# A change to a kernel

A Trainium2 kernel in Tile. Each change is traced through the code before it is run; then its result is given, and at the end why.

## The inputs

From the reference program:

~~~python
D_MODEL = 2048
BATCH = 1
SEQ = 256
DEPTH = 1
DEC_BATCH = 1
DEC_SEQ = 32
PAST_LEN = 128
CHUNK = 64
A_DK = 128
A_DV = 128
A_W = D_MODEL // 2
A_HEADS = A_W // A_DK
B_W = D_MODEL // 2
B_HEADDIM = 64
B_HEADS = B_W // B_HEADDIM
B_GROUPS = 2
B_DSTATE = 128
CONV_W = 4
B_CONV_DIM = B_W + 2 * B_GROUPS * B_DSTATE
C_W = D_MODEL // 2
C_GROUPS = 4
CMLP_CHUNK = 128
N_BRANCH = 3
D_FF = 4 * D_MODEL
IN_SIZES = (A_W, A_W, A_W, A_W, B_W, B_CONV_DIM, B_HEADS, C_W, C_W, N_BRANCH * D_MODEL)
IN_TOTAL = 4 * A_W + B_W + B_CONV_DIM + B_HEADS + 2 * C_W + N_BRANCH * D_MODEL
NORM_EPS = 1e-6
LB_FLOOR = 1e-30
kernel_name = 'hybrid_hgrn2_ssd_gmlp_stream_step'
~~~

The reference program's inputs, by name, type and shape:

~~~text
x_prompt: float32 [1, 256, 2048]
x_sample: float32 [1, 32, 2048]
state_hgrn: float32 [1, 1, 8, 128, 128]
state_ssm: float32 [1, 1, 16, 64, 128]
state_conv: float32 [1, 1, 3, 1536]
c_prompt: float32 [1, 2048]
c_sample: float32 [1, 2048]
norm1_g: float32 [1, 2048]
norm2_g: float32 [1, 2048]
w_mod: float32 [1, 2048, 12288]
b_mod: float32 [1, 12288]
w_in: float32 [1, 2048, 14864]
hgrn_lb: float32 [1, 1024]
hgrn_onorm_g: float32 [1, 1024]
ssm_conv_w: float32 [1, 4, 1536]
ssm_conv_b: float32 [1, 1536]
ssm_dt_bias: float32 [1, 16]
ssm_a_log: float32 [1, 16]
ssm_d: float32 [1, 16]
ssm_onorm_g: float32 [1, 1024]
cmlp_ln_g: float32 [1, 1024]
cmlp_ln_b: float32 [1, 1024]
cmlp_ws: float32 [1, 4, 128, 128]
cmlp_bs: float32 [1, 4, 128]
w_branch: float32 [1, 3072, 2048]
w_out: float32 [1, 2048, 2048]
w_up: float32 [1, 2048, 8192]
w_down: float32 [1, 8192, 2048]
final_g: float32 [2048]
~~~

## The kernel

This version passes the check below.

~~~python
from contextlib import ExitStack
from itertools import chain
import concourse.bass as bass
import concourse.tile as tile
from concourse import mybir
from concourse.masks import make_identity
from concourse._compat import with_exitstack
F32 = mybir.dt.float32
F32R = mybir.dt.float32r
U8 = mybir.dt.uint8
AF = mybir.ActivationFunctionType
ALU = mybir.AluOpType
PSUM = bass.MemoryType.PSUM
P = 128
D = 2048
NB = D // P
SEQ, DEC = 256, 32
T = SEQ + DEC
TX = T + 2
CH = ((0, 128), (128, 128), (256, 32))
SEGS = ((0, SEQ, 0), (SEQ, DEC, 1))
AH = 8
BH, BP, BG = 16, 64, 2
CVB = 12
DFF = 8192
EPS = 1e-6
LN2_50 = 34.657359027997264
COL_Q, COL_F, COL_I, COL_G = 0, 1024, 2048, 3072
COL_Z, COL_XBC, COL_DT = 4096, 5120, 6656
COL_U, COL_V, COL_GATE = 6672, 7696, 8720
@with_exitstack
def tile_step(ctx, tc, io, outs):
    nc = tc.nc
    V, S, G, TE = nc.vector, nc.scalar, nc.gpsimd, nc.tensor
    const = ctx.enter_context(tc.tile_pool(name="const", bufs=1))
    wpool = ctx.enter_context(tc.tile_pool(name="wpool", bufs=3))
    hpool = ctx.enter_context(tc.tile_pool(name="hpool", bufs=3 * NB))
    pmain = ctx.enter_context(tc.tile_pool(name="pmain", bufs=4, space=PSUM))
    paux = ctx.enter_context(tc.tile_pool(name="paux", bufs=2, space=PSUM))
    PRIO = 2500
    MTAG = ("raw", 5)
    MOD_PARTS = (2, 4, 3, 5)
    RA, RB, RC = 0.46, 0.46, 0.25
    MODR = 1.5
    RAW, WHI, WLO = 5, 3, 3
    EVB = 6
    EVP = 1500
    uid = [0]
    def nm(s):
        uid[0] += 1
        return f"{s}_{uid[0]}"
    def aux():
        return paux.tile([P, 512], F32, tag="aux", name=nm("aux"))
    mctx = ctx.enter_context(ExitStack())
    mconst = mctx.enter_context(tc.tile_pool(name="mconst", bufs=1))
    blk = mctx.enter_context(tc.tile_pool(name="blk", bufs=33))
    tmp = mctx.enter_context(tc.tile_pool(name="tmp", bufs=8))
    sml = mctx.enter_context(tc.tile_pool(name="sml", bufs=2))
    def bt(name, n=T):
        return blk.tile([P, n], F32, tag="blk", name=nm(name))
    def ht(name, dt=F32R):
        return hpool.tile([P, TX], dt, tag="h", name=nm(name))
    def tt(name, n=T):
        return tmp.tile([P, n], F32, tag="tmp", name=nm(name), padded_shape=[P, 296])
    def et(name):
        return tmp.tile([P, T], F32, tag="ev", name=nm(name), padded_shape=[P, 296], bufs=EVB)
    def t3(name):
        return blk.tile([P, 3, P], F32, tag="t3", name=nm(name), bufs=12)
    def t1(name):
        return sml.tile([P, P], F32, tag="t1", name=nm(name), bufs=6)
    ident = const.tile([P, P], F32, name="ident")
    make_identity(nc, ident)
    ones = const.tile([P, P], F32, name="ones")
    G.memset(ones, 1.0)
    eps_c = const.tile([P, 1], F32, name="eps_c")
    G.memset(eps_c, EPS)
    triu = const.tile([P, P], F32, name="triu")
    G.affine_select(out=triu, in_=ones, pattern=[[1, P]], compare_op=ALU.is_ge,
                    fill=0.0, base=0, channel_multiplier=-1)
    rst = const.tile([P, TX], F32, name="rst")
    G.memset(rst, 1.0)
    for c0, _ in CH:
        G.memset(rst[:, c0:c0 + 1], 0.0)
    selm = const.tile([P, 2], F32, name="selm")
    V.tensor_copy(out=selm, in_=ident[:, 0:2])
    for q in range(1, 4):
        V.tensor_add(out=selm, in0=selm, in1=ident[:, 32 * q:32 * q + 2])
    lv_masks = {}
    def level_mask(pool, L):
        m = t1("lvm")
        if L == 1:
            V.tensor_copy(out=m, in_=ident)
        else:
            h = L // 2
            n = P // L
            G.memset(m, 1.0)
            if n > 1:
                G.affine_select(out=m, in_=m, pattern=[[-L, n], [0, L]], compare_op=ALU.is_ge,
                                fill=0.0, base=0, channel_multiplier=1)
            G.affine_select(out=m, in_=m, pattern=[[L, n], [0, L]] if n > 1 else [[0, L]], compare_op=ALU.is_ge,
                            fill=0.0, base=h - 1, channel_multiplier=-1)
            G.affine_select(out=m, in_=m, pattern=[[0, n], [1, L]] if n > 1 else [[1, L]], compare_op=ALU.is_ge,
                            fill=0.0, base=-h, channel_multiplier=0)
        mu = pool.tile([P, P], U8, name=f"lvm{L}")
        V.tensor_copy(out=mu, in_=m)
        lv_masks[L] = mu
    crow = t1("crow")[0:32]
    with tc.high_priority(offset=2 * PRIO):
        nc.sync.dma_start(out=crow[0:16], in_=io["c_prompt"].rearrange("o (k p) -> (o k) p", p=P))
        nc.sync.dma_start(out=crow[16:32], in_=io["c_sample"].rearrange("o (k p) -> (o k) p", p=P))
    cT = const.tile([P, NB, 32], F32, name="cT")
    V.memset(cT, 0.0)
    with tc.high_priority(offset=2 * PRIO):
        ps = aux()
        TE.transpose(ps[:, 0:32], crow, ident[0:32, 0:32])
        S.activation(out=cT[:, :, 0:2].rearrange("p k s -> p s k"),
                     in_=ps[:, 0:32].rearrange("p (s k) -> p s k", s=2), func=AF.Silu)
    xrow = {}
    def load_x(engines, small):
        for i in range(6):
            w = min(3, NB - 3 * i) * P
            for c, (t0, n) in enumerate(CH[:2]):
                xrow[c, i] = t3("xt").rearrange("p a b -> p (a b)")[:, 0:w]
                engines[i // 3].dma_start(out=xrow[c, i], in_=io["x_prompt"][0, t0:t0 + n, i * 3 * P:i * 3 * P + w])
        for i in range(8):
            xrow[2, i] = small("xs", 2 * P)[0:DEC]
            G.dma_start(out=xrow[2, i], in_=io["x_sample"][0, :, i * 2 * P:(i + 1) * 2 * P])
    def transpose_x(j):
        ps = aux()
        for c, (t0, n) in enumerate(CH):
            i, k = divmod(j, 2 if c == 2 else 3)
            TE.transpose(ps[:, t0:t0 + n], xrow[c, i][:, k * P:(k + 1) * P], ident[0:n, 0:n])
        return ps
    with tc.high_priority(offset=2 * PRIO):
        load_x((S, nc.sync), bt)
    off = {}
    lists = ([("b_mod", 96), ("norm1_g", 16), ("norm2_g", 16)],
             [("hgrn_lb", 8), ("hgrn_onorm_g", 8), ("ssm_conv_w", 48), ("ssm_conv_b", 12), ("ssm_onorm_g", 8),
              ("cmlp_ln_g", 8), ("cmlp_ln_b", 8), ("final_g", 16)])
    pcols = []
    def load_params(i):
        tot = sum(n for _, n in lists[i])
        rows = t1("prow")[0:tot]
        r = 0
        for name, n in lists[i]:
            ap = io[name]
            if name == "ssm_conv_w":
                src = ap.rearrange("o j (k p) -> (o j k) p", p=P)
            elif name == "final_g":
                src = ap.rearrange("(k p) -> k p", p=P)
            else:
                src = ap.rearrange("o (k p) -> (o k) p", p=P)
            if i:
                G.dma_start(out=rows[r:r + n], in_=src)
            else:
                with tc.high_priority(offset=2 * PRIO):
                    nc.sync.dma_start(out=rows[r:r + n], in_=src)
            off[name] = (i, r)
            r += n
        cols = const.tile([P, tot], F32, name=f"pcol{i}")
        ps = aux()
        TE.transpose(ps[:, 0:tot], rows, ident[0:tot, 0:tot])
        V.tensor_copy(out=cols, in_=ps[:, 0:tot])
        pcols.append(cols)
    load_params(0)
    def par(name, j, n=1):
        i, r = off[name]
        return pcols[i][:, r + j:r + j + n]
    mod = const.tile([P, 6 * NB, 2], F32, name="mod")
    wm = io["w_mod"][0].rearrange("(k p) n -> p k n", p=P)
    def mod_stream(units):
        for u, (c0, w) in enumerate(units):
            ps = paux.tile([P, 512], F32, tag="modps", name=nm("modps"), bufs=2)
            nk = 1024 // w
            for q in range(NB // nk):
                with tc.high_priority(offset=PRIO):
                    raw = wpool.tile([P, nk, w], F32, tag="raw", name=nm("raw"), bufs=RAW)
                    nc.sync.dma_start(out=raw, in_=wm[:, nk * q:nk * (q + 1), c0:c0 + w])
                for i in range(nk):
                    k = nk * q + i
                    cg = k % 4
                    TE.matmul(ps[32 * cg:32 * cg + 32, 0:w], cT[:, k, :], raw[:, i, :],
                              start=k < 4, stop=k >= 12)
                if q == NB // nk - 1:
                    with tc.high_priority(offset=PRIO):
                        sb = wpool.tile([P, 512], F32, tag="modsb", name=nm("modsb"), bufs=1)
                        S.copy(out=sb[:, 0:w], in_=ps[:, 0:w])
                    mod_tail.append((c0 // P, w // P, ps, sb))
                if q == 1:
                    mod_flush()
                yield
        mod_flush()
    def mod_parts(parts):
        for part in parts:
            for half in range(2):
                ps = paux.tile([P, 512], F32, tag="modps", name=nm("modps"), bufs=2)
                c0 = part * D + half * 1024
                for k in range(NB):
                    with tc.high_priority(offset=PRIO):
                        raw = wpool.tile([P, 1024], F32, tag=MTAG[0], name=nm("mraw"), bufs=MTAG[1])
                        nc.sync.dma_start(out=raw, in_=wm[:, k, c0:c0 + 1024])
                    for cg in range(4):
                        TE.matmul(ps[32 * cg:32 * cg + 32, 0:256], cT[:, k, :], raw[:, cg * 256:(cg + 1) * 256],
                                  start=k == 0, stop=k == NB - 1)
                    if k == 1:
                        mod_flush()
                    yield
                with tc.high_priority(offset=PRIO):
                    sb = wpool.tile([P, 256], F32, tag="modsb", name=nm("modsb"), bufs=1)
                    S.copy(out=sb, in_=ps[:, 0:256])
                mod_tail.append((part * NB + half * 8, 0, ps, sb))
        mod_flush()
    mod_tail = []
    def mod_flush():
        while mod_tail:
            j, n, ps, sb = mod_tail.pop()
            if n:
                for b in range(n):
                    TE.matmul(ps[:, 2 * b:2 * b + 2], sb[:, b * P:(b + 1) * P], selm, start=True, stop=True)
                V.tensor_tensor(out=mod[:, j:j + n, :],
                                in0=ps[:, 0:2 * n].rearrange("p (b s) -> p b s", s=2),
                                in1=par("b_mod", j, n).unsqueeze(2).to_broadcast([P, n, 2]), op=ALU.add)
            else:
                for b in range(2):
                    TE.transpose(ps[:, b * P:(b + 1) * P], sb[:, b * P:(b + 1) * P], ident)
                v = ps[:, 0:2 * P].rearrange("p (b g r) -> p g b r", b=2, r=32)
                m = mod[:, j:j + 8, :].rearrange("p (g b) s -> p g b s", b=2)
                V.tensor_tensor(out=m, in0=v[:, :, :, 0:2], op=ALU.add,
                                in1=par("b_mod", j, 8).rearrange("p (g b) -> p g b", b=2).unsqueeze(3)
                                .to_broadcast([P, 4, 2, 2]))
    KG = ((0, 2), (2, 2), (4, 2), (6, 2), (8, 4), (12, 4))
    boot = [(part * D + k0 * P, nk * P) for k0, nk in KG for part in (0, 1)]
    mods = chain(mod_stream(boot), mod_parts(MOD_PARTS))
    mod_count = [0]
    def mod_steps(n):
        for _ in range(n):
            next(mods, None)
            mod_count[0] += 1
    def mod_drain(last):
        todo = 4 * NB + 2 * NB * (MOD_PARTS.index(last) + 1) + 2
        while mod_count[0] < todo:
            mod_steps(1)
    def product(w2d, col0, ncols, ahi, alo, evac, row0=0, n=T):
        evac2 = lambda j0, pts: [evac(j0 + b, p) for b, p in enumerate(pts)]
        nk = len(ahi)
        wv = w2d[row0:row0 + nk * P, :].rearrange("(k p) n -> p k n", p=P)
        for c0 in range(0, ncols, 256):
            product_group(wv, col0 + c0, nk, ahi, alo, evac2, c0 // P, n)
    ticks, mod_rate = [0.0], [RA]
    def product_part(wv, cols, k0, nk, ahi, alo, accs, first):
        with tc.high_priority(offset=PRIO):
            raw = wpool.tile([P, nk, 1024 // nk], F32, tag="raw", name=nm("raw"), bufs=RAW)
            for n, c in enumerate(cols):
                nc.sync.dma_start(out=raw[:, :, n * 256:(n + 1) * 256], in_=wv[:, k0:k0 + nk, c:c + 256])
            whi, wlo = halves(raw)
        pts = [pmain.tile([P, T], F32, tag="mm", name=nm("mm")) for _ in accs]
        for b, pt in enumerate(pts):
            cs = slice(b * P, (b + 1) * P)
            for i in range(nk):
                k = k0 + i
                TE.matmul(pt, whi[:, i, cs], alo[k], start=i == 0, stop=False)
                TE.matmul(pt, whi[:, i, cs], ahi[k], start=False, stop=False)
                TE.matmul(pt, wlo[:, i, cs], ahi[k], start=False, stop=i == nk - 1)
        with tc.high_priority(offset=EVP):
            for acc, pt in zip(accs, pts):
                if first:
                    S.copy(out=acc, in_=pt)
                else:
                    V.tensor_add(out=acc, in0=acc, in1=pt)
    def halves(raw):
        whi = wpool.tile(list(raw.shape), F32R, tag="whi", name=nm("whi"), bufs=WHI)
        wlo = wpool.tile(list(raw.shape), F32R, tag="wlo", name=nm("wlo"), bufs=WLO)
        S.copy(out=whi, in_=raw)
        V.tensor_sub(out=wlo, in0=raw, in1=whi)
        return whi, wlo
    def weights(wv, col, q):
        with tc.high_priority(offset=PRIO):
            raw = wpool.tile([P, 4, 256], F32, tag="raw", name=nm("raw"), bufs=RAW)
            nc.sync.dma_start(out=raw, in_=wv[:, q:q + 4, col:col + 256])
            return halves(raw)
    def product_group(wv, col, nk, ahi, alo, evac, j0, n=T):
        pts = [pmain.tile([P, n], F32, tag="mm", name=nm("mm")) for _ in range(2)]
        for q in range(0, nk, 4):
            whi, wlo = weights(wv, col, q)
            for b in range(2):
                cs = slice(b * P, (b + 1) * P)
                for i in range(4):
                    k = q + i
                    TE.matmul(pts[b], whi[:, i, cs], alo[k], start=k == 0, stop=False)
                    TE.matmul(pts[b], whi[:, i, cs], ahi[k], start=False, stop=False)
                    TE.matmul(pts[b], wlo[:, i, cs], ahi[k], start=False, stop=k == nk - 1)
            ticks[0] += mod_rate[0]
            mod_steps(int(ticks[0]))
            ticks[0] %= 1
        with tc.high_priority(offset=EVP):
            evac(j0, pts)
    rsb = bt("rsb")
    st = sml.tile([P, 3, 10], F32, tag="xst", name="xst", bufs=1)
    V.memset(st, 0.0)
    with tc.high_priority(offset=PRIO):
        for i in range(8):
            for c, src in ((c, xrow.get((c, i))) for c in range(3)):
                if src is not None:
                    n, w = src.shape
                    junk = aux()
                    S.activation(out=junk[0:n, 0:w], in_=src, func=AF.Square, accum_out=st[0:n, c, i:i + 1])
    mod_steps(8)
    V.tensor_reduce(out=st[:, :, 8], in_=st[:, :, 0:8], axis=mybir.AxisListType.X, op=ALU.add)
    S.activation(out=st[:, :, 9], in_=st[:, :, 8], func=AF.Sqrt, scale=1.0 / D, bias=eps_c)
    V.reciprocal(out=st[:, :, 8], in_=st[:, :, 9])
    ps = aux()
    for c, (t0, n) in enumerate(CH):
        TE.matmul(ps[:, t0:t0 + n], st[0:n, c, 8:9].to_broadcast([n, P]), ident[0:n, 0:n],
                  start=True, stop=True)
    V.tensor_copy(out=rsb[:, 0:T], in_=ps[:, 0:T])
    xn = {}
    def make_xn(k0, nk):
        for j in range(k0, k0 + nk):
            ps = transpose_x(j)
            xn[j] = ht("xn", F32)[:, 0:T]
            V.tensor_mul(out=xn[j], in0=ps[:, 0:T], in1=rsb[:, 0:T])
    s1 = const.tile([P, NB, 2], F32, name="s1")
    s2 = const.tile([P, NB, 2], F32, name="s2")
    def mod_scale(dst, name, part, j0, n):
        V.scalar_tensor_tensor(out=dst[:, j0:j0 + n, :], in0=mod[:, part * NB + j0:part * NB + j0 + n, :],
                               scalar=1.0, in1=par(name, j0, n).unsqueeze(2).to_broadcast([P, n, 2]),
                               op0=ALU.add, op1=ALU.mult)
    hhi, hlo = [], []
    def make_h(k0, nk):
        mod_flush()
        mod_scale(s1, "norm1_g", 1, k0, nk)
        for j in range(k0, k0 + nk):
            hf = tt("hf")
            for t0, n, s in SEGS:
                la = S.activation(out=hf[:, t0:t0 + n], in_=xn[j][:, t0:t0 + n], func=AF.Identity,
                             scale=s1[:, j, s:s + 1], bias=mod[:, j, s:s + 1])
            hi, lo = ht("hhi")[:, 0:T], ht("hlo")[:, 0:T]
            V.tensor_copy(out=hi, in_=hf)
            last = V.tensor_sub(out=lo, in0=hf, in1=hi)
            hhi.append(hi)
            hlo.append(lo)
        return last.ins, la.ins
    win = io["w_in"][0]
    wv_in = win.rearrange("(k p) n -> p k n", p=P)
    lbt = mconst.tile([P, 6, AH], F32, name="lbt")
    lb, lnlb, ln1m, om, cdf = (lbt[:, i] for i in range(5))
    def setup_a():
        for L in (128, 64, 32, 16, 8, 4, 2, 1):
            level_mask(const, L)
        tq = lbt[:, 5]
        V.tensor_sub(out=tq, in0=par("hgrn_lb", 0, AH), in1=par("hgrn_lb", 0, AH))
        S.activation(out=tq, in_=tq, func=AF.Exp)
        V.reciprocal(out=lb, in_=tq)
        V.tensor_mul(out=tq, in0=tq, in1=lb)
        V.tensor_sub(out=lb, in0=tq, in1=tq)
        V.tensor_scalar(out=tq, in0=lb, scalar1=1e-30, scalar2=float(2.0 ** 50), op0=ALU.max, op1=ALU.mult)
        S.activation(out=lnlb, in_=tq, func=AF.Ln)
        V.tensor_scalar_add(out=lnlb, in0=lnlb, scalar1=-LN2_50)
        V.tensor_scalar(out=om, in0=lb, scalar1=-1.0, scalar2=1.0, op0=ALU.mult, op1=ALU.add)
        S.activation(out=ln1m, in_=om, func=AF.Ln)
        V.tensor_sub(out=cdf, in0=ln1m, in1=lnlb)
    bA, kA, qA, gA, vA = {}, {}, {}, {}, {}
    def evac_f(h0, pts):
        hs = range(len(pts))
        az, l1, sp = ([et(x) for _ in pts] for x in ("az", "l1", "sp"))
        for i in hs:
            S.activation(out=az[i], in_=pts[i], func=AF.Abs)
        ld = tc.keep_in_program_order(S.preload_act_table_set("natural_log_exp_and_others"))
        with tc.issue_after(ld.ins):
            for i in hs:
                S.activation(out=az[i], in_=az[i], func=AF.Exp, scale=-1.0)
            for i in hs:
                S.activation(out=l1[i], in_=az[i], func=AF.Ln, bias=1.0)
                V.scalar_tensor_tensor(out=sp[i], in0=pts[i], scalar=0.0, in1=l1[i], op0=ALU.max, op1=ALU.add)
                V.scalar_tensor_tensor(out=l1[i], in0=pts[i], scalar=0.0, in1=l1[i], op0=ALU.min, op1=ALU.subtract)
            for i in hs:
                h, ls, dd = h0 + i, l1[i], az[i]
                S.activation(out=dd, in_=ls, func=AF.Abs, bias=cdf[:, h:h + 1])
                S.activation(out=dd, in_=dd, func=AF.Exp, scale=-1.0)
                S.activation(out=dd, in_=dd, func=AF.Ln, bias=1.0)
                kA[h] = bt("kA")
                S.activation(out=kA[h], in_=sp[i], func=AF.Exp, scale=-1.0, bias=ln1m[:, h:h + 1])
                V.tensor_scalar(out=ls, in0=ls, scalar1=ln1m[:, h:h + 1], scalar2=lnlb[:, h:h + 1],
                                op0=ALU.add, op1=ALU.max)
                V.tensor_add(out=ls, in0=ls, in1=dd)
                bA[h] = bt("bA")
                V.tensor_tensor_scan(out=bA[h], data0=rst[:, 0:T], data1=ls, initial=0.0, op0=ALU.mult, op1=ALU.add)
    def to_tokens(dst, src):
        pt = aux()
        for c, (t0, n) in enumerate(CH):
            TE.transpose(pt[0:n, c * P:(c + 1) * P], src[:, t0:t0 + n], ident)
        S.copy(out=dst[:, 0:2], in_=pt[:, 0:2 * P].rearrange("p (c f) -> p c f", c=2))
        V.tensor_copy(out=dst[0:DEC, 2], in_=pt[0:DEC, 2 * P:3 * P])
    def evac_i(h, ps):
        iv = et("iv")
        S.copy(out=iv, in_=ps)
        vA[h] = t3("vA")
        to_tokens(vA[h], iv)
    def evac_q(h, ps):
        qA[h] = bt("qA")
        S.activation(out=qA[h], in_=ps, func=AF.Silu)
    def evac_g(h, ps):
        gA[h] = bt("gA")
        S.activation(out=gA[h], in_=ps, func=AF.Silu)
    oA = {}
    def mixer_a(h):
        q, k, b = qA[h], kA[h], bA[h]
        att = tt("att")
        G.memset(att, 0.0)
        for L in (1, 2, 4, 8, 16, 32, 64, 128):
            W = T if L <= 32 else SEQ
            if L > 1:
                n, hf = W // L, L // 2
                v3 = lambda a: a[:, 0:W].rearrange("p (n l) -> p n l", l=L)
                br = v3(b)[:, :, hf - 1:hf].to_broadcast([P, n, hf])
                z = tt("z")
                zv = v3(z)
                V.tensor_tensor(out=zv[:, :, 0:hf], in0=br, in1=v3(b)[:, :, 0:hf], op=ALU.subtract)
                V.tensor_tensor(out=zv[:, :, hf:L], in0=v3(b)[:, :, hf:L], in1=br, op=ALU.subtract)
                S.activation(out=z[:, 0:W], in_=z[:, 0:W], func=AF.Exp)
                V.tensor_tensor(out=zv[:, :, 0:hf], in0=zv[:, :, 0:hf], in1=v3(k)[:, :, 0:hf], op=ALU.mult)
                V.tensor_tensor(out=zv[:, :, hf:L], in0=zv[:, :, hf:L], in1=v3(q)[:, :, hf:L], op=ALU.mult)
                zl, zr = z, z
            else:
                zl, zr = k, q
            pa = aux()
            for c, (t0, m) in enumerate(CH):
                if t0 < W:
                    TE.matmul(pa[0:m, t0:t0 + m], zl[:, t0:t0 + m], zr[:, t0:t0 + m], start=True, stop=True)
            mk = lv_masks[L]
            V.copy_predicated(out=att[:, 0:SEQ].rearrange("p (c t) -> p c t", t=P),
                              mask=mk.unsqueeze(1).to_broadcast([P, 2, P]),
                              data=pa[:, 0:SEQ].rearrange("p (c t) -> p c t", t=P))
            if W == T:
                V.copy_predicated(out=att[0:DEC, SEQ:T], mask=mk[0:DEC, 0:DEC], data=pa[0:DEC, SEQ:T])
        eb = tt("eb")
        S.activation(out=eb[:, 128:T], in_=b[:, 128:T], func=AF.Exp)
        qe = tt("qe")
        V.tensor_mul(out=qe[:, 128:T], in0=eb[:, 128:T], in1=q[:, 128:T])
        kd = tt("kd")
        for c, (t0, n) in enumerate(CH):
            S.activation(out=kd[:, t0:t0 + n], in_=b[:, t0:t0 + n], func=AF.Exp, scale=-1.0,
                         bias=b[:, t0 + n - 1:t0 + n])
        V.tensor_mul(out=kd, in0=kd, in1=k)
        kt = t3("kt")
        to_tokens(kt, kd)
        sA = t1("sA")
        G.dma_start(out=sA, in_=io["state_hgrn"][0, 0, h])
        pst = aux()
        for c, (t0, n) in enumerate(CH):
            TE.matmul(pst[:, c * P:(c + 1) * P], kt[0:n, c], vA[h][0:n, c], start=True, stop=True)
        st = [t1("stA") for _ in range(3)]
        V.tensor_copy(out=st[0], in_=pst[:, 0:P])
        V.scalar_tensor_tensor(out=st[1], in0=st[0], scalar=eb[:, 255:256], in1=pst[:, P:2 * P],
                               op0=ALU.mult, op1=ALU.add)
        V.scalar_tensor_tensor(out=st[2], in0=sA, scalar=eb[:, 287:288], in1=pst[:, 2 * P:3 * P],
                               op0=ALU.mult, op1=ALU.add)
        G.dma_start(out=outs[2][0, 0, h], in_=st[1])
        G.dma_start(out=outs[5][0, 0, h], in_=st[2])
        po = aux()
        for c, (t0, n) in enumerate(CH):
            TE.matmul(po[:, t0:t0 + n], vA[h][0:n, c], att[0:n, t0:t0 + n], start=True, stop=c == 0)
            if c:
                TE.matmul(po[:, t0:t0 + n], st[0] if c == 1 else sA, qe[:, t0:t0 + n], start=False, stop=True)
        sq = tt("sq")
        S.activation(out=sq, in_=po[:, 0:T], func=AF.Square)
        r = inv_rms(sq, 1.0 / P)
        oA[h] = q
        V.scalar_tensor_tensor(out=oA[h], in0=po[:, 0:T], scalar=par("hgrn_onorm_g", h), in1=r[:, 0:T],
                               op0=ALU.mult, op1=ALU.mult)
        V.tensor_mul(out=oA[h], in0=oA[h], in1=gA[h])
    def inv_rms(sq, scale):
        pq = aux()
        TE.matmul(pq[:, 0:T], ones, sq[:, 0:T], start=True, stop=True)
        r = tt("rms")
        S.activation(out=r[:, 0:T], in_=pq[:, 0:T], func=AF.Sqrt, scale=scale, bias=eps_c)
        V.reciprocal(out=r[:, 0:T], in_=r[:, 0:T])
        return r
    each = lambda ev: (lambda j0, pts: [ev(j0 + b, p) for b, p in enumerate(pts)])
    def split_y(ys):
        his, los = [], []
        for j in range(8):
            hi, lo = ht("yhi")[:, 0:T], ht("ylo")[:, 0:T]
            S.copy(out=hi, in_=ys[j])
            V.tensor_sub(out=lo, in0=ys[j], in1=hi)
            his.append(hi)
            los.append(lo)
        return his, los
    HX = T + 6
    xbc = {}
    cstT = mconst.tile([P, 36], F32, name="cstT")
    def setup_conv():
        cst = sml.tile([36, P], F32, tag="cst", name="cst", bufs=1)
        G.dma_start(out=cst, in_=io["state_conv"][0, 0].rearrange("t (k p) -> (t k) p", p=P))
        ps = aux()
        TE.transpose(ps[:, 0:36], cst, ident[0:36, 0:36])
        V.tensor_copy(out=cstT, in_=ps[:, 0:36])
    cnew = mconst.tile([P, 2, 3, CVB], F32, name="cnew")
    def evac_xbc(j, ps):
        xp = tmp.tile([P, HX], F32, tag="ev", name=nm("xp"), padded_shape=[P, 296], bufs=EVB)
        G.memset(xp[:, 0:3], 0.0)
        S.copy(out=xp[:, 3:3 + SEQ], in_=ps[:, 0:SEQ])
        G.tensor_copy(out=xp[:, 259:262], in_=cstT.rearrange("p (t k) -> p t k", k=CVB)[:, :, j])
        S.copy(out=xp[:, 262:HX], in_=ps[:, SEQ:T])
        G.tensor_copy(out=cnew[:, 0, :, j], in_=xp[:, 256:259])
        G.tensor_copy(out=cnew[:, 1, :, j], in_=xp[:, 291:294])
        cv = tmp.tile([P, 291], F32, tag="ev", name=nm("cv"), padded_shape=[P, 296], bufs=EVB)
        V.tensor_scalar(out=cv, in0=xp[:, 0:291], scalar1=par("ssm_conv_w", j), scalar2=par("ssm_conv_b", j),
                        op0=ALU.mult, op1=ALU.add)
        for i in range(1, 4):
            V.scalar_tensor_tensor(out=cv, in0=xp[:, i:i + 291], scalar=par("ssm_conv_w", i * CVB + j), in1=cv,
                                   op0=ALU.mult, op1=ALU.add)
        xbc[j] = bt("xbc")
        S.activation(out=xbc[j][:, 0:SEQ], in_=cv[:, 0:SEQ], func=AF.Silu)
        S.activation(out=xbc[j][:, SEQ:T], in_=cv[:, 259:291], func=AF.Silu)
    zB = {}
    def evac_z(j, ps):
        zB[j] = bt("zB")
        S.activation(out=zB[j], in_=ps, func=AF.Silu)
    def pair_rows(out, j, rows):
        for a in range(2):
            TE.matmul(out[a * BP:(a + 1) * BP], ident[0:BH, 2 * j + a:2 * j + a + 1].to_broadcast([BH, BP]), rows,
                      start=True, stop=True)
    dtc = mconst.tile([BH, 4], F32, name="dtc")
    dcol = mconst.tile([P, BH // 2], F32, name="dcol")
    def setup_dt():
        with nc.allow_non_contiguous_dma("16 values each"):
            G.dma_start(out=dtc[:, 0:1], in_=io["ssm_dt_bias"].rearrange("o h -> h o"))
            G.dma_start(out=dtc[:, 1:2], in_=io["ssm_a_log"].rearrange("o h -> h o"))
            G.dma_start(out=dtc[:, 2:3], in_=io["ssm_d"].rearrange("o h -> h o"))
        S.activation(out=dtc[:, 3:4], in_=dtc[:, 1:2], func=AF.Exp)
        V.tensor_scalar_mul(out=dtc[:, 3:4], in0=dtc[:, 3:4], scalar1=-1.0)
        ps = aux()
        for j in range(BH // 2):
            pair_rows(ps[:, j:j + 1], j, dtc[:, 2:3])
        V.tensor_copy(out=dcol, in_=ps[:, 0:BH // 2])
    dts = {}
    def do_dt():
        wdt = tmp.tile([P, NB, BH], F32, tag="tmp", name="wdt")
        with nc.allow_non_contiguous_dma("16 columns"):
            G.dma_start(out=wdt, in_=win[:, COL_DT:COL_DT + BH].rearrange("(k p) n -> p k n", p=P))
        wh = tmp.tile([P, NB, BH], F32R, tag="tmp", name="wdth")
        wl = tmp.tile([P, NB, BH], F32R, tag="tmp", name="wdtl")
        S.copy(out=wh, in_=wdt)
        V.tensor_sub(out=wl, in0=wdt, in1=wh)
        ps = aux()
        for k in range(NB):
            TE.matmul(ps[0:BH, 0:T], wh[:, k], hlo[k], start=k == 0, stop=False)
            TE.matmul(ps[0:BH, 0:T], wh[:, k], hhi[k], start=False, stop=False)
            TE.matmul(ps[0:BH, 0:T], wl[:, k], hhi[k], start=False, stop=k == NB - 1)
        z, l1, dt, dd = (tt(x)[0:BH, :] for x in ("zdt", "ldt", "dt", "ddt"))
        ac, ea = (mconst.tile([BH, T], F32, name=x) for x in ("acum", "eacum"))
        S.activation(out=z, in_=ps[0:BH, 0:T], func=AF.Identity, bias=dtc[:, 0:1])
        S.activation(out=l1, in_=z, func=AF.Abs)
        S.activation(out=l1, in_=l1, func=AF.Exp, scale=-1.0)
        S.activation(out=l1, in_=l1, func=AF.Ln, bias=1.0)
        V.scalar_tensor_tensor(out=dt, in0=z, scalar=0.0, in1=l1, op0=ALU.max, op1=ALU.add)
        V.tensor_scalar_mul(out=l1, in0=dt, scalar1=dtc[:, 3:4])
        V.tensor_tensor_scan(out=ac, data0=rst[0:BH, 0:T], data1=l1, initial=0.0, op0=ALU.mult, op1=ALU.add)
        for c, (t0, n) in enumerate(CH):
            S.activation(out=dd[:, t0:t0 + n], in_=ac[:, t0:t0 + n], func=AF.Exp, scale=-1.0,
                         bias=ac[:, t0 + n - 1:t0 + n])
        V.tensor_mul(out=dd, in0=dd, in1=dt)
        S.activation(out=ea[:, 128:T], in_=ac[:, 128:T], func=AF.Exp)
        pt = aux()
        for c, (t0, n) in enumerate(CH):
            for i, a in enumerate((dt, ac, dd)):
                o = (c * 3 + i) * BH
                TE.transpose(pt[0:n, o:o + BH], a[:, t0:t0 + n], ident[0:BH, 0:BH])
        tkm = mconst.tile([P, 3, 3, BH], F32, name="tkm")
        V.tensor_copy(out=tkm[:, 0:2], in_=pt[:, 0:6 * BH].rearrange("p (c i h) -> p c i h", c=2, i=3))
        V.tensor_copy(out=tkm[0:DEC, 2], in_=pt[0:DEC, 6 * BH:9 * BH].rearrange("p (i h) -> p i h", i=3))
        eal = mconst.tile([P, 2, BH], F32, name="eal")
        dg = mconst.tile([BH, 2, BH], F32, name="dg")
        for i, col in enumerate((255, 287)):
            V.tensor_scalar_mul(out=dg[:, i], in0=ident[0:BH, 0:BH], scalar1=ea[:, col:col + 1])
        pe = aux()
        TE.matmul(pe[:, 0:2 * BH], ones[0:BH, :], dg.rearrange("p i h -> p (i h)"), start=True, stop=True)
        V.tensor_copy(out=eal, in_=pe[:, 0:2 * BH].rearrange("p (i h) -> p i h", i=2))
        dts.update(ac=ac, ea=ea, tkm=tkm, eal=eal)
    ssB = {}
    cbB, btB = {}, {}
    def mixer_b_cb(g):
        Bf, Cf = xbc[8 + g], xbc[10 + g]
        pc = aux()
        for c, (t0, n) in enumerate(CH):
            TE.matmul(pc[0:n, t0:t0 + n], Bf[:, t0:t0 + n], Cf[:, t0:t0 + n], start=True, stop=True)
        cb = cbB[g] = bt("cb")
        V.tensor_tensor(out=cb[:, 0:SEQ].rearrange("p (c t) -> p c t", t=P),
                        in0=pc[:, 0:SEQ].rearrange("p (c t) -> p c t", t=P),
                        in1=triu.unsqueeze(1).to_broadcast([P, 2, P]), op=ALU.mult)
        V.tensor_tensor(out=cb[0:DEC, SEQ:T], in0=pc[0:DEC, SEQ:T], in1=triu[0:DEC, 0:DEC], op=ALU.mult)
        btB[g] = t3("btk")
        to_tokens(btB[g], Bf)
    def mixer_b(j):
        g = j // 4
        ac, ea, tkm, eal = (dts[n] for n in ("ac", "ea", "tkm", "eal"))
        Cf, cb, btk = xbc[10 + g], cbB[g], btB[g]
        ssm_rows = lambda ap: ap[0, 0].rearrange("(j a) p n -> j (a p) n", a=2)[j]
        sin = t1("sin")
        G.dma_start(out=sin, in_=ssm_rows(io["state_ssm"]))
        pi = aux()
        TE.transpose(pi[:, 0:P], sin, ident)
        snT = t1("snT")
        S.copy(out=snT, in_=pi[:, 0:P])
        px = aux()
        xdt, xdd, st = t3("xdt"), t3("xdd"), t3("stB")
        for c, (t0, n) in enumerate(CH):
            TE.transpose(px[0:n, c * P:(c + 1) * P], xbc[j][:, t0:t0 + n], ident)
        for i, dst in ((0, xdt), (2, xdd)):
            h2 = lambda a: a.rearrange("p c (h d) -> p c h d", d=BP)
            V.tensor_tensor(out=h2(dst[:, 0:2]), in0=h2(px[:, 0:256].rearrange("p (c f) -> p c f", c=2)),
                            in1=tkm[:, 0:2, i, 2 * j:2 * j + 2].unsqueeze(3).to_broadcast([P, 2, 2, BP]), op=ALU.mult)
            V.tensor_tensor(out=h2(dst[0:DEC, 2:3]), in0=h2(px[0:DEC, 256:384].rearrange("p (c f) -> p c f", c=1)),
                            in1=tkm[0:DEC, 2:3, i, 2 * j:2 * j + 2].unsqueeze(3).to_broadcast([DEC, 1, 2, BP]),
                            op=ALU.mult)
        pn = aux()
        for c, (t0, n) in enumerate(CH):
            TE.matmul(pn[:, c * P:(c + 1) * P], btk[0:n, c], xdd[0:n, c], start=True, stop=True)
        S.copy(out=st[:, 0], in_=pn[:, 0:P])
        for c in (1, 2):
            src = st[:, 0] if c == 1 else snT
            V.tensor_tensor(out=st[:, c].rearrange("p (h d) -> p h d", d=BP),
                            in0=src.rearrange("p (h d) -> p h d", d=BP),
                            in1=eal[:, c - 1, 2 * j:2 * j + 2].unsqueeze(2).to_broadcast([P, 2, BP]), op=ALU.mult)
        V.tensor_add(out=st[:, 1:3], in0=st[:, 1:3], in1=pn[:, P:3 * P].rearrange("p (c n) -> p c n", c=2))
        pf = aux()
        for i in range(2):
            TE.transpose(pf[:, i * P:(i + 1) * P], st[:, 1 + i], ident)
        so = [t1("so") for _ in range(2)]
        for i, o in ((0, 3), (1, 6)):
            S.copy(out=so[i], in_=pf[:, i * P:(i + 1) * P])
            G.dma_start(out=ssm_rows(outs[o]), in_=so[i])
        py = aux()
        for a in range(2):
            hh = 2 * j + a
            pa = aux()
            TE.matmul(pa[:, 0:T], ident[0:BH, hh:hh + 1].to_broadcast([BH, P]), ac, start=True, stop=True)
            m = tt("m")
            for c, (t0, n) in enumerate(CH):
                V.tensor_scalar(out=m[0:n, t0:t0 + n], in0=pa[0:n, t0:t0 + n],
                                scalar1=tkm[0:n, c, 1, hh:hh + 1], scalar2=0.0, op0=ALU.subtract, op1=ALU.min)
            for n, t0, w in ((P, 0, SEQ), (DEC, SEQ, DEC)):
                S.activation(out=m[0:n, t0:t0 + w], in_=m[0:n, t0:t0 + w], func=AF.Exp)
                V.tensor_mul(out=m[0:n, t0:t0 + w], in0=m[0:n, t0:t0 + w], in1=cb[0:n, t0:t0 + w])
            for c, (t0, n) in enumerate(CH):
                TE.matmul(py[a * BP:(a + 1) * BP, t0:t0 + n], xdt[0:n, c, a * BP:(a + 1) * BP], m[0:n, t0:t0 + n],
                          start=True, stop=True)
        po = aux()
        TE.matmul(po[:, 0:P], st[:, 0], Cf[:, 128:256], start=True, stop=True)
        TE.matmul(po[:, P:160], snT, Cf[:, 256:T], start=True, stop=True)
        pair_rows(po[:, 160:320], j, ea[:, 128:T])
        e2 = tt("e2")
        S.copy(out=e2[:, 0:160], in_=po[:, 160:320])
        V.tensor_mul(out=e2[:, 0:160], in0=e2[:, 0:160], in1=po[:, 0:160])
        y = xbc[j]
        V.scalar_tensor_tensor(out=y, in0=y, scalar=dcol[:, j:j + 1], in1=py[:, 0:T], op0=ALU.mult, op1=ALU.add)
        V.tensor_add(out=y[:, 128:T], in0=y[:, 128:T], in1=e2[:, 0:160])
        V.tensor_mul(out=y, in0=y, in1=zB[j])
        sq = tt("sq")
        S.activation(out=sq, in_=y, func=AF.Square)
        if j % 4 == 0:
            ssB[g] = bt("ssB")
            G.tensor_copy(out=ssB[g], in_=sq[:, 0:T])
        else:
            G.tensor_add(out=ssB[g], in0=ssB[g], in1=sq[:, 0:T])
        if j % 4 == 3:
            r = inv_rms(ssB[g], 1.0 / 512)
            for i in range(4 * g, 4 * g + 4):
                V.scalar_tensor_tensor(out=xbc[i], in0=xbc[i], scalar=par("ssm_onorm_g", i), in1=r[:, 0:T],
                                       op0=ALU.mult, op1=ALU.mult)
    merged, mhi, mlo = {}, {}, {}
    G0 = 8
    sg0 = {}
    def evac_gate0(j, ps):
        sg0[j] = ps
        S.activation(out=sg0[j], in_=ps, func=AF.Sigmoid)
    def branch(kk, first, y, last=False):
        yhi, ylo = split_y(y)
        wv_b = io["w_branch"][0][kk * 1024:(kk + 1) * 1024, :].rearrange("(k p) n -> p k n", p=P)
        sg = sg0 if first else {}
        def evac_gate(j, ps):
            sg[j] = et("sg")
            S.activation(out=sg[j], in_=ps, func=AF.Sigmoid)
        def evac_y(j, ps):
            if first:
                merged[j] = sg[j] if j < G0 else bt("mrg")
                V.tensor_mul(out=merged[j], in0=sg[j], in1=ps)
            else:
                V.tensor_mul(out=sg[j], in0=sg[j], in1=ps)
                V.tensor_add(out=merged[j], in0=merged[j], in1=sg[j])
                if last:
                    mhi[j] = blk.tile([P, T], F32R, tag="blk", name=nm("mhi"))
                    S.copy(out=mhi[j], in_=merged[j])
                    mlo[j] = blk.tile([P, T], F32R, tag="blk", name=nm("mlo"))
                    V.tensor_sub(out=mlo[j], in0=merged[j], in1=mhi[j])
        for j0 in range(0, NB, 2):
            if j0 not in sg:
                product_group(wv_in, COL_GATE + kk * D + j0 * P, NB, hhi, hlo, each(evac_gate), j0)
            product_group(wv_b, j0 * P, 8, yhi, ylo, each(evac_y), j0)
            yield
    def steps(gen, n):
        for _ in range(n):
            next(gen, None)
    wsT = mconst.tile([P, 4, P], F32, name="wsT")
    bsb = mconst.tile([P, 4, P], F32, name="bsb")
    def setup_c():
        wsr = [t1("wsr") for _ in range(4)]
        for g in range(4):
            G.dma_start(out=wsr[g], in_=io["cmlp_ws"][0, g])
        ps = aux()
        for g in range(4):
            TE.transpose(ps[:, g * P:(g + 1) * P], wsr[g], ident)
        V.tensor_copy(out=wsT, in_=ps.rearrange("p (g t) -> p g t", t=P))
        G.affine_select(out=wsT, in_=wsT, pattern=[[0, 4], [1, P]], compare_op=ALU.is_ge, fill=0.0,
                        base=0, channel_multiplier=-1)
        G.dma_start(out=bsb, in_=io["cmlp_bs"][0].partition_broadcast(P))
    vC, uC = {}, {}
    mean = {}
    def evac_v(j, ps):
        vC[j] = ps
        S.activation(out=vC[j], in_=ps, func=AF.Gelu)
        if j == 0:
            mean["s"] = bt("sumC")
            G.tensor_copy(out=mean["s"], in_=vC[j])
        else:
            G.tensor_add(out=mean["s"], in0=mean["s"], in1=vC[j])
    def evac_u(j, ps):
        uC[j] = ps
        S.activation(out=uC[j], in_=ps, func=AF.Gelu)
    def mixer_c():
        pm = aux()
        TE.matmul(pm[:, 0:T], ones, mean["s"], start=True, stop=True)
        mu = bt("mu")
        S.activation(out=mu, in_=pm[:, 0:T], func=AF.Copy, scale=1.0 / 1024)
        ss = bt("ssC")
        for j in range(8):
            V.tensor_sub(out=vC[j], in0=vC[j], in1=mu)
            sq = ss if j == 0 else tt("sq")
            S.activation(out=sq[:, 0:T], in_=vC[j], func=AF.Square)
            if j:
                G.tensor_add(out=ss, in0=ss, in1=sq[:, 0:T])
        rs = inv_rms(ss, 1.0 / 1024)
        vt = []
        for j in range(8):
            V.tensor_mul(out=vC[j], in0=vC[j], in1=rs[:, 0:T])
            V.tensor_scalar(out=vC[j], in0=vC[j], scalar1=par("cmlp_ln_g", j), scalar2=par("cmlp_ln_b", j),
                            op0=ALU.mult, op1=ALU.add)
            vt.append(t3("vtC"))
            to_tokens(vt[j], vC[j])
            G.dma_start(out=outs[8][0, 0, :, j * P:(j + 1) * P], in_=vt[j][0:DEC, 2])
        return vt
    def finish_c(j, vt):
        g = j // 2
        pm = aux()
        for c, (t0, n) in enumerate(CH):
            TE.matmul(pm[:, t0:t0 + n], vt[j][0:n, c], wsT[0:n, g, 0:n], start=True, stop=True)
        y = tt("yC")
        V.tensor_tensor(out=y[:, 0:SEQ].rearrange("p (c t) -> p c t", t=P),
                        in0=pm[:, 0:SEQ].rearrange("p (c t) -> p c t", t=P),
                        in1=bsb[:, g:g + 1, :].to_broadcast([P, 2, P]), op=ALU.add)
        V.tensor_add(out=y[:, SEQ:T], in0=pm[:, SEQ:T], in1=bsb[:, g, 0:DEC])
        V.tensor_mul(out=uC[j], in0=uC[j], in1=y)
    part = ([(COL_V, j, each(evac_v)) for j in range(0, 8, 2)] + [(COL_U, j, each(evac_u)) for j in range(0, 8, 2)]
            + [(COL_XBC, j, each(evac_xbc)) for j in range(8, CVB, 2)]
            + [(COL_GATE + 2 * D, j, each(evac_gate0)) for j in range(0, G0, 2)])
    accs = [[bt("acc") for _ in range(2)] for _ in part]
    make_xn(*KG[0])
    last = make_h(*KG[0])
    make_xn(*KG[1])
    need = [sum(2 * NB * n // 8 for _, n in KG[:i + 1]) for i in range(len(KG))]
    done, made, e = need[0], 1, 0.0
    for g, (k0, nk) in enumerate(KG):
        if g == 3:
            with tc.issue_after(last[0]), tc.issue_after(last[1]):
                load_params(1)
                setup_conv()
                setup_c()
                setup_dt()
                setup_a()
        m = 4 // nk
        for n in range(0, len(part), m):
            e += MODR if done < need[-1] + 2 else RA
            while e >= 1 or (n == 0 and made <= g and done < need[made]):
                mod_steps(1)
                done += 1
                e -= 1
            while made < len(KG) and (done >= need[made] + 2 or n == 0 and made <= g):
                last = make_h(*KG[made])
                made += 1
                if made < len(KG):
                    make_xn(*KG[made])
            es = part[n:n + m]
            product_part(wv_in, [c0 + j * P for c0, j, _ in es], k0, nk, hhi, hlo,
                         [a for acc in accs[n:n + m] for a in acc], g == 0)
            if g == len(KG) - 1:
                with tc.high_priority(offset=EVP):
                    for (c0, j, ev), acc in zip(es, accs[n:n + m]):
                        ev(j, acc)
    do_dt()
    vt = mixer_c()
    for j in range(8):
        finish_c(j, vt)
    mixer_b_cb(0)
    mixer_b_cb(1)
    bC = branch(2, True, uC)
    for h in range(0, AH, 2):
        product_group(wv_in, COL_F + h * P, NB, hhi, hlo, evac_f, h)
        product_group(wv_in, COL_I + h * P, NB, hhi, hlo, each(evac_i), h)
        product_group(wv_in, COL_Q + h * P, NB, hhi, hlo, each(evac_q), h)
        product_group(wv_in, COL_G + h * P, NB, hhi, hlo, each(evac_g), h)
        mixer_a(h)
        mixer_a(h + 1)
        steps(bC, 2)
    bA_ = None
    mod_rate[0] = RB
    for j in range(0, 8, 2):
        product_group(wv_in, COL_XBC + j * P, NB, hhi, hlo, each(evac_xbc), j)
        product_group(wv_in, COL_Z + j * P, NB, hhi, hlo, each(evac_z), j)
        mixer_b(j)
        mixer_b(j + 1)
        if bA_ is None:
            bA_ = branch(0, False, oA)
        steps(bA_, 2)
    ps = aux()
    TE.transpose(ps[0:72, 0:P], cnew.rearrange("p s t k -> p (s t k)"), ident)
    cno = sml.tile([72, P], F32, tag="cno", name="cno", bufs=1)
    V.tensor_copy(out=cno, in_=ps[0:72, 0:P])
    G.dma_start(out=outs[4][0, 0].rearrange("t (k p) -> (t k) p", p=P), in_=cno[0:36])
    G.dma_start(out=outs[7][0, 0].rearrange("t (k p) -> (t k) p", p=P), in_=cno[36:72])
    load_x((nc.sync, nc.sync), tt)
    steps(branch(1, False, xbc, True), 8)
    mod_drain(3)
    x1, h2hi, h2lo = [], [], []
    mod_scale(s2, "norm2_g", 4, 0, NB)
    def evac_out(j, ps):
        hi, lo = ht("h2hi"), ht("h2lo")
        for t0, n, s in SEGS:
            V.scalar_tensor_tensor(out=x1[j][:, t0:t0 + n], in0=ps[:, t0:t0 + n],
                                   scalar=mod[:, 2 * NB + j, s:s + 1], in1=x1[j][:, t0:t0 + n],
                                   op0=ALU.mult, op1=ALU.add)
        for t0, n, s in SEGS:
            S.activation(out=hi[:, t0:t0 + n], in_=x1[j][:, t0:t0 + n], func=AF.Copy, scale=s2[:, j, s:s + 1])
        for t0, n, s in SEGS:
            V.scalar_tensor_tensor(out=lo[:, t0:t0 + n], in0=x1[j][:, t0:t0 + n], scalar=s2[:, j, s:s + 1],
                                   in1=hi[:, t0:t0 + n], op0=ALU.mult, op1=ALU.subtract)
        V.tensor_copy(out=hi[:, T:TX], in_=mod[:, 3 * NB + j])
        V.tensor_sub(out=lo[:, T:TX], in0=mod[:, 3 * NB + j], in1=hi[:, T:TX])
        h2hi.append(hi)
        h2lo.append(lo)
        if j == 0:
            S.activation(out=rst[:, 0:T], in_=x1[j], func=AF.Square)
        else:
            sq = et("sq")
            S.activation(out=sq, in_=x1[j], func=AF.Square)
            (V if j > NB - 4 else G).tensor_add(out=rst[:, 0:T], in0=rst[:, 0:T], in1=sq)
    wv_out = io["w_out"][0].rearrange("(k p) n -> p k n", p=P)
    for j in range(0, NB, 2):
        for i in (j, j + 1):
            x1.append(ht("x1", F32)[:, 0:T])
            S.copy(out=x1[i], in_=transpose_x(i)[:, 0:T])
        product_group(wv_out, j * P, NB, mhi, mlo, each(evac_out), j)
    mod_rate[0] = RC
    mctx.close()
    npool = ctx.enter_context(tc.tile_pool(name="npool", bufs=4))
    def nt(name):
        return npool.tile([P, T], F32, tag="nt", name=nm(name), padded_shape=[P, TX], bufs=8)
    def x_tile(name):
        return npool.tile([P, T], F32, tag="x", name=nm(name), bufs=NB)
    def rms2():
        ps = aux()
        TE.matmul(ps[:, 0:T], ones, rst[:, 0:T], start=True, stop=True)
        S.activation(out=rst[:, 0:T], in_=ps[:, 0:T], func=AF.Sqrt, scale=1.0 / D, bias=eps_c)
        V.reciprocal(out=rst[:, 0:T], in_=rst[:, 0:T])
    wup, wdn = io["w_up"][0], io["w_down"][0]
    NS = DFF // D
    yacc = {}
    fin, turned = {}, {}
    stage = [npool.tile([P, 3, 512], F32, name=f"stage{q}", bufs=1) for q in range(4)]
    def final(j):
        sq = nt("sqf")
        S.activation(out=sq, in_=x1[j], func=AF.Square)
        if j == 0 or j >= NB - 2:
            fin[j] = sq
        else:
            (V if j > NB - 6 else G).tensor_add(out=fin[0], in0=fin[0], in1=sq)
        V.tensor_scalar_mul(out=x1[j], in0=x1[j], scalar1=par("final_g", j))
    def turn(j):
        pt = turned[j] = aux()
        for c, (t0, n) in enumerate(CH):
            TE.transpose(pt[0:n, c * P:(c + 1) * P], x1[j][:, t0:t0 + n], ident)
        if j < NB - 2:
            st = stage[j // 4][:, :, (j % 4) * P:(j % 4 + 1) * P]
            S.copy(out=st[:, 0:2], in_=pt[:, 0:SEQ].rearrange("p (c f) -> p c f", c=2))
            V.tensor_copy(out=st[0:DEC, 2], in_=pt[0:DEC, SEQ:3 * P])
    for sl in range(NS):
        uhi, ulo = {}, {}
        def evac_up(j, ps):
            if sl == 0 and j == 0:
                rms2()
            r = npool.tile([P, TX], F32, tag="nt", name=nm("r"), bufs=8)
            V.tensor_mul(out=r, in0=ps, in1=rst)
            for t0, n, s in SEGS:
                S.activation(out=r[:, t0:t0 + n], in_=r[:, t0:t0 + n], func=AF.Relu, bias=r[:, T + s:T + s + 1])
            r = r[:, 0:T]
            V.tensor_mul(out=r, in0=r, in1=r)
            uhi[j] = npool.tile([P, T], F32R, tag="u", name=nm("uhi"), bufs=36)
            ulo[j] = npool.tile([P, T], F32R, tag="u", name=nm("ulo"), bufs=36)
            S.copy(out=uhi[j], in_=r)
            V.tensor_sub(out=ulo[j], in0=r, in1=uhi[j])
        def evac_dn(j, ps):
            if sl == 0:
                yacc[j] = x_tile("yacc")
                V.tensor_copy(out=yacc[j], in_=ps)
                return
            y = ps
            if sl < NS - 1:
                y = yacc[j]
                V.tensor_add(out=y, in0=y, in1=ps)
            if sl >= NS - 2:
                for t0, n, s in SEGS:
                    V.scalar_tensor_tensor(out=x1[j][:, t0:t0 + n], in0=y[:, t0:t0 + n],
                                           scalar=mod[:, 5 * NB + j, s:s + 1], in1=x1[j][:, t0:t0 + n],
                                           op0=ALU.mult, op1=ALU.add)
            if sl == NS - 1:
                final(j)
                if j % 2 and j > 2:
                    turn(j - 3)
                    turn(j - 2)
        product(wup, sl * D, D, h2hi, h2lo, evac_up, n=TX)
        product(wdn, 0, D, [uhi[j] for j in range(NB)], [ulo[j] for j in range(NB)], evac_dn, row0=sl * D)
    pr = paux.tile([P, 512], F32, tag="modps", name="pr", bufs=2)
    parts = [0, NB - 2, NB - 1]
    for c, (t0, n) in enumerate(CH):
        for j in parts:
            TE.matmul(pr[0:n, c:c + 1], fin[j][:, t0:t0 + n], ones[:, 0:1], start=j == 0, stop=j == NB - 1)
    turn(NB - 2)
    turn(NB - 1)
    rc = npool.tile([P, 3], F32, name="rc", bufs=1)
    V.memset(rc, 1.0)
    S.activation(out=rc[:, 0:2], in_=pr[:, 0:2], func=AF.Sqrt, scale=1.0 / D, bias=eps_c)
    S.activation(out=rc[0:DEC, 2:3], in_=pr[0:DEC, 2:3], func=AF.Sqrt, scale=1.0 / D, bias=eps_c[0:DEC])
    V.reciprocal(out=rc, in_=rc)
    for q in range(4):
        for c, (t0, n) in enumerate(CH):
            w = 2 * P if q == 3 else 4 * P
            todo = [(stage[q][0:n, c, 0:w], stage[q][0:n, c, 0:w])]
            if q == 3:
                todo += [(stage[q][0:n, c, (j % 4) * P:(j % 4 + 1) * P], turned[j][0:n, c * P:(c + 1) * P])
                         for j in parts[1:]]
            for i, (o, x) in enumerate(todo):
                if c == 1 or i == 1:
                    S.activation(out=o, in_=x, func=AF.Copy, scale=rc[0:n, c:c + 1])
                else:
                    V.tensor_scalar_mul(out=o, in0=x, scalar1=rc[0:n, c:c + 1])
        fs = slice(q * 512, (q + 1) * 512)
        nc.sync.dma_start(out=outs[0][0, :, fs].rearrange("(c p) f -> p c f", p=P), in_=stage[q][:, 0:2])
        nc.sync.dma_start(out=outs[1][0, :, fs], in_=stage[q][0:DEC, 2])
_INS = ["x_prompt", "x_sample", "state_hgrn", "state_ssm", "state_conv", "c_prompt", "c_sample",
        "norm1_g", "norm2_g", "w_mod", "b_mod", "w_in", "hgrn_lb", "hgrn_onorm_g", "ssm_conv_w",
        "ssm_conv_b", "ssm_dt_bias", "ssm_a_log", "ssm_d", "ssm_onorm_g", "cmlp_ln_g", "cmlp_ln_b",
        "cmlp_ws", "cmlp_bs", "w_branch", "w_out", "w_up", "w_down", "final_g"]
_OUTS = [(1, 256, 2048), (1, 32, 2048), (1, 1, 8, 128, 128), (1, 1, 16, 64, 128), (1, 1, 3, 1536),
         (1, 1, 8, 128, 128), (1, 1, 16, 64, 128), (1, 1, 3, 1536), (1, 1, 32, 1024)]
def kernel(**inputs):
    import numpy as _np
    import concourse.bacc as _bacc
    import concourse.tile as _tile
    from concourse import mybir as _mybir
    from concourse.bass_utils import run_bass_kernel_spmd as _run
    nc = _bacc.Bacc("TRN2", target_bir_lowering=False, num_devices=1)
    arrays, io, outs = {}, {}, []
    for name in _INS:
        a = _np.ascontiguousarray(inputs[name])
        arrays[f"in_{name}_dram"] = a
        io[name] = nc.dram_tensor(f"in_{name}_dram", a.shape, _mybir.dt.from_np(a.dtype), kind="ExternalInput").ap()
    for i, shape in enumerate(_OUTS):
        outs.append(nc.dram_tensor(f"out_{i}_dram", shape, _mybir.dt.float32, kind="ExternalOutput").ap())
    with _tile.TileContext(nc) as tc:
        tile_step(tc, io, outs)
    r = _run(nc, [arrays], core_ids=[0])
    return tuple(r.results[0][f"out_{i}_dram"] for i in range(len(_OUTS)))
~~~

## The check

Each version is built for the chip and then run in the instruction-level simulator with its race detector on. The run must end, and the outputs must be finite and agree with the reference within bounds. A version can fail by a data race, a semaphore race, a deadlock, NaN or inf, wrong values, a read of memory that it has not written, or a refusal by the build. The simulator fills memory that was never written with NaN and refuses most reads of bytes that still belong to an earlier tile. Tile gives a tile its slot at its first write; tiles of one tag take their slots in the order in which the code first writes them, while other ready work may be reordered; a deadlock over slots is found when the kernel is built. The race detector takes semaphore waits and drains, with what follows from them, as order. Queue order serves between TensorE's matmuls and transposes, except in the row-tile case below; on another engine it does not order a compute instruction's write after an earlier compute instruction's read, whatever the distance. It also counts as data races, when nothing orders them, two engines on one PSUM bank and 32-partition quadrant, reads included; two matmuls from different row tiles of one tiling mode into one bank and quadrant; and two Pool instructions in which different Q7 cores both read or both write the same 16 partitions, the cores being counted from each operand's start partition. A wait on an engine's compute instruction covers its earlier compute instructions. Most reads of SBUF or PSUM bytes last written under another tensor's name are refused, padding included.

## Change 1, to the kernel above

~~~diff
--- before.py
+++ after.py
@@ -53,8 +53,8 @@
         return paux.tile([P, 512], F32, tag="aux", name=nm("aux"))
     mctx = ctx.enter_context(ExitStack())
     mconst = mctx.enter_context(tc.tile_pool(name="mconst", bufs=1))
-    blk = mctx.enter_context(tc.tile_pool(name="blk", bufs=33))
-    tmp = mctx.enter_context(tc.tile_pool(name="tmp", bufs=8))
+    blk = mctx.enter_context(tc.tile_pool(name="blk", bufs=34))
+    tmp = mctx.enter_context(tc.tile_pool(name="tmp", bufs=10))
     sml = mctx.enter_context(tc.tile_pool(name="sml", bufs=2))
     def bt(name, n=T):
         return blk.tile([P, n], F32, tag="blk", name=nm(name))
~~~

### Trace

1. Two adjacent lines change. `blk` goes from `bufs=33` to 34, which touches tag `blk` only, because `t3` carries its own `bufs=12`. `tmp` goes from `bufs=8` to 10, which touches tag `tmp` only, because `ev` carries `bufs=EVB`. No PSUM pool, shape, index, instruction or priority changes.

2. Space comes first, per partition, in bytes rounded up to 32. The Trainium skill's SBUF page gives 224 KiB active less 16 KiB descriptor scratch, so about 208 KiB.
 - `const`: `ident`, `ones`, `triu` 1536, `eps_c` and `selm` 64, `rst` 1184, `cT` 2048, `pcol0` 512, `pcol1` 480, `mod` 768, `s1` and `s2` 256, eight U8 masks 1024. Sum 7872.
 - `wpool`: `raw` 5 x 4096, `whi` and `wlo` 3 x 4096 each, `modsb` 2048. Sum 47104.
 - `hpool`: 48 x 1184 = 56832.
 - These three make 111808 and stay to the end.

3. The `mctx` pools sit on top of that.
 - `mconst`: `lbt` 192, `cstT` 160, `cnew` 288, `dtc` and `dcol` 64, `wsT` and `bsb` 4096, `acum` and `eacum` 2304, `tkm` 576, `eal` and `dg` 256. Sum 7936.
 - `blk`: 34 x 1152 = 39168, plus `t3` 12 x 1536 = 18432.
 - `tmp`: 10 x 1184 = 11840, plus `ev` 6 x 1184 = 7104.
 - `sml`: `t1` 6 x 512, `cst` 512, `xst` 128, `cno` 512. Sum 4224.
 - Total 111808 + 7936 + 57600 + 18944 + 4224 = 200512. The growth is 1152 + 2368 = 3520, and about 12,300 remain below the limit.

4. Does the second phase still fit? `mctx.close()` precedes `npool`: `nt` 8 x 1184, `x` 16 x 1152, `u` 36 x 1152, four stages of 6144, `rc` 32, sum 93984. With the lower pools that is 205792, unchanged by the diff. The first phase remains smaller than this existing peak, so neither peak refuses the build.

5. Could the added slots create a slot deadlock? First trips for `blk`: `load_x((S, nc.sync), bt)` takes eight `xs` tiles, `rsb` one, and `accs` twenty-eight (14 entries of `part` times two). The sum of 37 exceeds 34, but the `xs` slots come free after the last `transpose_x` of chunk 2. The `acc` tiles take slots only at `S.copy(out=acc, in_=pt)` under `first`, that is, at g == 0.

6. At g == 0, `rsb` and the 28 accumulators hold 29 slots. Five remain for `xs` tiles, where there were four. Each `xs` tile holds two 128-column blocks; KG[0] and KG[1] consume columns 0 to 3, which frees tiles 0 and 1 early. Tiles 2 to 7 hold six slots until later `make_xn` calls. That count, 35, exceeds 34 if all accumulators must be written before more `xs` tiles are freed. It also exceeded 33 in the passing code, so it needs resolving.

7. The loop resolves it: `made` advances inside the g == 0 loop whenever `done >= need[made] + 2`, with `e += MODR` at 1.5 per trip, m being 2 and the trips seven. That gives about ten mod steps against `need` growing by 4 for each width-2 group. Starting from need[0] = 8 (4 per K-block pair being 2*16*2//8 = 8), one further group is made and `make_xn(*KG[2])` runs, freeing tile 2. Five tiles plus 29 is 34; so correction to step 6: at most 34 are needed at once if that call precedes the last accumulators. In program order the writes of the last trips come after it or may wait for it; one slot more than the passing 33 can only satisfy such a wait earlier.

8. Middle and late trips: `mixer_a` draws `att`, one `z` per level, `eb`, `qe`, `kd`, `sq`, `rms` from `tmp`. `do_dt` holds `wdt`, `wdth`, `wdtl` then four [16,288] tiles. The last load, `load_x((nc.sync, nc.sync), tt)`, holds eight `xs` tiles until `transpose_x(15)`. With eight slots, any later `tt` would have waited; `branch` and `evac_out` use `et` and `bt` instead. With ten, two slots stand spare.

9. Can a changed rotation expose unwritten bytes? `att` is fully cleared by `G.memset(att, 0.0)`. `z` is written in both halves over 0:W and read only there. `eb` and `qe` are written and read over 128:T, `e2` over 0:160, `m` over the same rows and columns. `wdt` is filled whole. Accumulators are copied before they are added to. No reader depends on what a slot held earlier.

10. Ordering: reuse of a slot in these tags is covered by the releases Tile generates from all accessors, and no hand-written wait or tick count names a slot. PSUM tiles and Pool operand start partitions are the same, so bank and core conflicts gain no new pair.

11. Weighing: no certain fault appears. The riskiest new access is the first write into the extra slots while eight `xs` tiles and 28 accumulators compete. It is closed by `blk` and `tmp` only growing, with 200512 under about 208 KiB. The forecast is a pass, the residue being an altered schedule.

Verdict before the run: it passes the check (chance of passing: 95 in 100).

### Result

The version passed the check.

## Why change 1 passed

A near version deadlocked:

~~~text
DeadlockException: Deadlock detected!
Tile mlo_2260_13428 (needed by I-13429, InstTensorTensor from kernel.py::696) is waiting for a slot of tag 'blk' of pool 'blk' (bufs=31); all of that tag's slots are held by mhi_2039_11897, mhi_2041_11903, mhi_2070_12115, mhi_2072_12121, mhi_2103_12339, mhi_2105_12345, mhi_2133_12551, mhi_2135_12557, mhi_2164_12769, mhi_2166_12775, mhi_2195_12987, mhi_2197_12993, mhi_2226_13205, mhi_2228_13211, mhi_2259_13426, mlo_2040_11899, mlo_2042_11905, mlo_2071_12117, mlo_2073_12123, mlo_2104_12341, mlo_2106_12347, mlo_2134_12553, mlo_2136_12559, mlo_2165_12771, mlo_2167_12777, mlo_2196_12989, mlo_2198_1 [cut]
[cut]
~~~

From that version to this one:

~~~diff
--- before.py
+++ after.py
@@ -54,6 +54,6 @@
     mctx = ctx.enter_context(ExitStack())
     mconst = mctx.enter_context(tc.tile_pool(name="mconst", bufs=1))
-    blk = mctx.enter_context(tc.tile_pool(name="blk", bufs=31))
-    tmp = mctx.enter_context(tc.tile_pool(name="tmp", bufs=8))
+    blk = mctx.enter_context(tc.tile_pool(name="blk", bufs=34))
+    tmp = mctx.enter_context(tc.tile_pool(name="tmp", bufs=10))
     sml = mctx.enter_context(tc.tile_pool(name="sml", bufs=2))
     def bt(name, n=T):
~~~

The tightest place in tag `blk` is the end of `branch(1, False, xbc, True)`. There `evac_y` takes a slot for `mhi[j]` and one for `mlo[j]`, and `V.tensor_sub(out=mlo[j], in0=merged[j], in1=mhi[j])` still reads `merged[j]` when `mlo[j]` needs its slot. No `mhi` or `mlo` comes free earlier, because every `product_group(wv_out, ...)` reads all 32.

At j=15 that is 16 `mhi`, 15 `mlo` and `merged[15]`, 32 held, and `mlo[15]` is the 33rd. `bufs=34` leaves one spare; the 33 of the kernel before the change fits exactly.

With `bufs=31` the message names `mlo_2260_13428`, needed by an `InstTensorTensor`, as waiting for a slot, while 15 `mhi` holders are printed. That is likely j=14: 15 `mhi`, 14 `mlo`, `merged[14]` and `merged[15]` fill 31. `merged[14]` frees only after the waiting subtraction, and `merged[15]` only after later evacuations; the printed list is cut before the `merged` holders. The `tmp` half plays no part: 8 stands in the passing kernel. The rule, slots held until the last access, fits the message and the code. 32 slots: not run, but by the same count `mlo[15]` would block.

On a chip. No chip run of this version is shown, and a pass in the simulator leaves that open.

The trace in hindsight. The forecast was right. Step 11 decided it by growth under the space limit, and steps 2 to 4 recount correctly. It named the wrong tightest spot: "eight `xs` tiles and 28 accumulators compete"; the 33-slot `mhi`/`mlo` peak was never counted.

Step 7, "`need` growing by 4 for each width-2 group": it grows by 2*16*2//8 = 8, so the threshold is 18, met in the seventh trip after exactly ten steps. Its 34 then exceeds the passing 33, a wait that the later `make_xn` can relieve, likely by tile 3.

Step 8, "one `z` per level": `if L > 1` gives seven for eight levels. Nor are all eight `xs` tiles held until `transpose_x(15)`: tile i is last read by `transpose_x(2*i + 1)`, so their slots come free in turn, and `evac_out` draws from `et` and `ht`, not `bt`.

The result settles the doubts on space and slots for this build.

To carry over. When a pool's `bufs` changes, find the loop where tiles of that tag pile up unreleased, here `mhi` and `mlo`, and count the last trip with the source tile that the blocked write still reads.
